# A change to a kernel

A Trainium2 kernel in raw Bass. Each change is traced through the code before it is run; then its result is given, and at the end why.

## The inputs

From the reference program:

~~~python
D_MODEL = 1024
BATCH = 1
SEQ = 512
DEPTH = 1
DEC_BATCH = 1
DEC_SEQ = 32
PAST_LEN = 128
CHUNK = 64
N_HEADS = D_MODEL // 128
HEAD_DIM = 64
V_DIM = 2 * HEAD_DIM
QK_WIDTH = N_HEADS * 2 * HEAD_DIM
V_WIDTH = N_HEADS * V_DIM
ROT_DIM = HEAD_DIM // 4
ROPE_THETA = 500000.0
ATTN_SCALE = HEAD_DIM ** -0.5
Q_BLOCK = 128
POOL_WINDOWS = (2, 4, 8, 16)
N_POOL_GROUPS = 4
POOL_WIDTH = D_MODEL // 2
POOL_GROUP_DIM = POOL_WIDTH // N_POOL_GROUPS
POOL_BUF = max(POOL_WINDOWS) - 1
N_EXPERT_GROUPS = 4
EXPERTS_PER_GROUP = 4
N_EXPERTS = N_EXPERT_GROUPS * EXPERTS_PER_GROUP
EXPERT_TOP_K = 2
EXPERT_HIDDEN = D_MODEL // 2
IN_WIDTH = POOL_WIDTH + 2 * QK_WIDTH + V_WIDTH + 2 * D_MODEL
IN_SPLITS = (POOL_WIDTH, POOL_WIDTH + QK_WIDTH, POOL_WIDTH + 2 * QK_WIDTH, POOL_WIDTH + 2 * QK_WIDTH + V_WIDTH)
RMS_EPS = 1e-6
kernel_name = 'hybrid_pool_diffattn_hiermoe_stream_step'
~~~

The reference program's inputs, by name, type and shape:

~~~text
x_prompt: float32 [1, 512, 1024]
x_sample: float32 [1, 32, 1024]
cache_k: float32 [1, 1, 128, 8, 128]
cache_v: float32 [1, 1, 128, 8, 128]
state_pool: float32 [1, 1, 15, 512]
norm_mix_g: float32 [1, 1024]
w_in: float32 [1, 1024, 5632]
b_gate: float32 [1, 2048]
lambda_q1: float32 [1, 64]
lambda_k1: float32 [1, 64]
lambda_q2: float32 [1, 64]
lambda_k2: float32 [1, 64]
subln_g: float32 [1, 128]
pool_w: float32 [1, 4, 128, 128]
pool_scale: float32 [1, 512]
w_pool_branch: float32 [1, 512, 1024]
w_attn_branch: float32 [1, 1024, 1024]
w_out: float32 [1, 1024, 1024]
norm_ffn_g: float32 [1, 1024]
w_router_group: float32 [1, 1024, 4]
b_router_group: float32 [1, 4]
w_router_expert: float32 [1, 4, 1024, 4]
b_router_expert: float32 [1, 4, 4]
w_expert_gate: float32 [1, 16, 1024, 512]
w_expert_up: float32 [1, 16, 1024, 512]
w_expert_down: float32 [1, 16, 512, 1024]
final_norm_g: float32 [1024]
~~~

## The kernel

This version passes the check below. Parts that the changes do not touch are left out, as marked.

~~~python
import math
from contextlib import ExitStack
import concourse.bass as bass
import numpy as np
from concourse import mybir
F32 = mybir.dt.float32
F32R = mybir.dt.float32r
I32 = mybir.dt.int32
ALU = mybir.AluOpType
ACT = mybir.ActivationFunctionType
AX = mybir.AxisListType
P = 128
D = 1024
KD = D // P
SEQ, DEC, PAST = 512, 32, 128
TOK = SEQ + DEC
HALF = TOK // 2
NT = 5
LAST = P - DEC
HEADS, HD, CHUNK = 8, 64, 64
POOLW, NG, GD, BUF = 512, 4, 128, 15
WINDOWS = (2, 4, 8, 16)
EPS = 1e-6
SCALE = HD ** -0.5
LAM_INIT = 0.8 - 0.6 * math.exp(-0.3 * 0)
ROT, THETA = 16, 500000.0
EXPERTS, EG, EPG, HID = 16, 4, 4, 512
# ... lines 28 to 30 left out
TILES_PER_EXPERT = -(-TOK // P)
ROWS = TILES_PER_EXPERT * EXPERTS
TILE_COLS = TILES_PER_EXPERT + 1
TAIL = 2
# ... lines 35 to 37 left out
SLOT = 1024
RA, S, RM = 4, 4, 24
C_ID, C_COS, C_SIN, C_INV, C_TRI, C_ONE = 0, 128, 288, 448, 508, 636
C_IOTA, C_VAL, C_LIST, C_STEP, C_TILE, C_NONE, C_SLOT, C_W = (
    764, 780, 785, 795, 799, 805, 806, 934)
def constants():
# ... lines 44 to 49 left out
    for col, f in ((C_COS, np.cos), (C_SIN, np.sin)):
# ... lines 51 to 54 left out
    c[:, C_TRI:C_TRI + P] = np.triu(np.ones((P, P)), 1)
    c[:, C_ONE:C_ONE + P] = 1.0
    c[:, C_IOTA:C_IOTA + EXPERTS] = np.arange(EXPERTS) - 99
    valid = np.ones((P, NT))
    valid[:LAST, 4] = 0
    c[:, C_VAL:C_VAL + NT] = valid
    tok = np.arange(NT * P).reshape(NT, P).T.astype(np.float32)
    tok[:, 4] = np.arange(SEQ - LAST, TOK)
    for k in range(2):
        c[:, C_LIST + NT * k:C_LIST + NT * (k + 1)] = valid * (2 * tok + k + 1)
    c[:, C_STEP:C_STEP + TILES_PER_EXPERT - 1] = P * np.arange(1, TILES_PER_EXPERT)
    c[:, C_TILE:C_TILE + TILE_COLS] = np.arange(TILE_COLS) % TILES_PER_EXPERT
    c[:, C_NONE] = NO_ROW + 1 + np.arange(P)
    c[:, C_SLOT:C_SLOT + P] = np.arange(P)
    return c
def build(nc, a, o):
    base0 = nc.sbuf_base
    base0 = (base0 + 63) // 64 * 64
    K = 1024
    ends = [0]
    def at(name, off, shape, dt=F32):
        n = int(np.prod(shape[1:])) * 4
        ends[0] = max(ends[0], off + n)
        return nc.alloc_sbuf_tensor_at(name, shape, dt, offset=base0 + off)
# ... lines 79 to 86 left out
    with ExitStack() as ctx:
        sem = lambda n: ctx.enter_context(nc.semaphore(n))
        wh = at("wh", 0, [P, S, SLOT], F32R)
        wl = at("wl", 16 * K, [P, S, SLOT], F32R)
        x = at("x", 32 * K, [P, NT, D])
        small = region(52 * K)
        cst = small("cst", [P, C_W])
        bg = small("bg", [P, 16])
# ... lines 95 to 100 stand in the diff
        warmed = small("warmed", [P, 1])
        rsx = small("rsx", [P, NT])
# ... lines 103 to 111 left out
        idi = small("idi", [P, ROWS + 2], I32)
        ydi = small("ydi", [P, ROWS + 2], I32)
        wr = small("wr", [P, KD, EG + EXPERTS])
        rb = small("rb", [P, EG + EXPERTS])
        idn = small("idn", [P, 2], I32)
# ... lines 117 to 123 left out
        HR = 58 * K + 64
# ... lines 125 to 150 left out
        r2 = region(HR)
        mh = r2("mh", [P, KD, TOK], F32R)
# ... lines 153 to 158 stand in the diff
        xh = r3("xh", [P, KD, P], F32R)
        xl = r3("xl", [P, KD, P], F32R)
        slot_hot = at("slot_hot", r3.pos[0], [P, 2, NT, P], F32R)
        hid = r3("hid", [P, HID])
        hsl = r3("hsl", [P, HID])
        hh = r3("hh", [P, 4, P], F32R)
        hl = r3("hl", [P, 4, P], F32R)
        item_w = at("item_w", r3.pos[0], [P, 2, 2, NT, TILE_COLS * EXPERTS], F32R)
# ... lines 167 to 175 left out
        mA = at("mA", 153 * K, [P, KD, TOK])
# ... lines 177 to 180 left out
        rawM = at("rawM", 99 * K, [P, RM, SLOT])
        r5 = region(195 * K)
        h2T = r5("h2T", [P, KD, P])
        lg = r5("lg", [P, NT, EG + EXPERTS])
        ra = [r5(f"ra{i}", [P, NT, EXPERTS]) for i in range(4)]
        chosen = r5("chosen", [P, 2, NT, EXPERTS])
        cum = r5("cum", [P, NT + 1, EXPERTS])
# ... lines 188 to 190 left out
        lv = r5("lv", [P, ROWS])
        lw = r5("lw", [P, ROWS])
        rt = r5("rt", [P, 16, NT])
        assert r5.pos[0] <= 203 * K, r5.pos[0]
        woh = [at(f"woh{i}", o * K, [P, 2, SLOT], F32R) for i, o in enumerate((99, 119))]
        wol = [at(f"wol{i}", o * K, [P, 2, SLOT], F32R) for i, o in enumerate((107, 127))]
        hb = at("hb", 187 * K, [P, 2, D])
# ... lines 198 to 202 left out
        gb = at("gb", 203 * K, [P, D])
# ... lines 204 to 210 left out
        ps = ctx.enter_context(nc.psum_tensor("ps", [P, 8, 512], F32))
        h2d = nc.dram_tensor("h2_rows", [TOK, D], F32, kind="Internal").ap()
        acc_rows = nc.dram_tensor("sum_rows", [TOK, D], F32, kind="Internal").ap()
        id_in, cst_in, w_small, x_in = sem("id_in"), sem("cst_in"), sem("w_small"), [sem(f"x_in{t}") for t in range(NT)]
        raw_in = [sem(f"raw_in{i}") for i in range(RA)]
        raw_h = [sem(f"raw_head{i}") for i in range(RA)]
        hi_done, lo_done, mm_done = sem("hi_done"), sem("lo_done"), sem("mm_done")
        dch, ach = sem("dve_chain"), sem("act_chain")
        ms_done, rt_done, xn_done, xt_mm, xt_hi, xt_lo = (sem(n) for n in (
            "ms_done", "root_done", "xn_done", "xt_mm", "xt_hi", "xt_lo"))
# ... lines 221 to 229 left out
        sq_done, cl_done, an_done, at_mm, at_hi, at_lo = sem("sq_done"), sem("clamp_done"), sem("an_done"), sem("at_mm"), sem("at_hi"), sem("at_lo")
        ab_sum, ab_hi, ab_lo, o_mm, o_ev = (sem(n) for n in (
            "ab_sum", "ab_hi", "ab_lo", "o_mm", "o_ev"))
        gb_in, h2_done, h2_mm, h2_ev, lg_mm, gd_done, ge_done, sel_done, pos_mm, hot_done, ls_mm, id_done, xg_clear = (
# ... lines 234 to 239 left out
        m_hi, m_lo, m_mm, p_go, xg_mm, xg_hi, xg_lo = (sem(n) for n in (
            "m_hi", "m_lo", "m_mm", "pool_go", "xg_mm", "xg_hi", "xg_lo"))
        si_done, hid_done, hid_mm, hid_hi, hid_lo, y_ev = (sem(n) for n in (
            "silu_done", "hid_done", "hid_mm", "hid_hi", "hid_lo", "y_ev"))
        g_in = [sem(f"gather_in{i}") for i in range(2)]
# ... lines 245 to 251 stand in the diff
        acc_in, wgt_done, lw_mm, lw_done = sem("acc_in"), sem("wgt_done"), sem("lw_mm"), sem("lw_done")
        y15_sum, rs15, y15_done = sem("last_sum"), sem("last_scale"), sem("last_done")
        g_ch, s_ch = sem("gather_copy"), sem("scatter_copy")
        id_m = cst[:, C_ID:C_ID + P]
        col = lambda t: slice(P * t, P * t + P) if t < 4 else slice(TOK - P, TOK)
        w_in = a["w_in"][0]
        def columns(w, c0, rows0, rows=4):
# ... lines 259 to 275 left out
        AB0 = GB0 + 8
        O0 = AB0 + 8
        NCH = O0 + 8
        LAST_ROWS, MAP = (next(j for j, (s, i, _) in enumerate(jobs) if (s, i) == v) for v in (("last", 0), ("pl", 1)))
        act_jobs = [j for j, (s, _, _) in enumerate(jobs) if s != "pA"]
        dve_jobs = [j for j, (s, _, _) in enumerate(jobs) if s in ("pl", "pA")]
# ... lines 282 to 290 stand in the diff
            return WH if n < GB0 else SLOT
        def later_source(n):
            if n < AB0:
# ... lines 294 to 308 left out
        new_k, new_v = o["new_k_prompt"][0, 0], o["new_v_prompt"][0, 0]
# ... lines 310 to 319 stand in the diff
            xp, xs = a["x_prompt"][0], a["x_sample"][0]
            sp.dma_start(x[:, 0, :], xp[0:P]).then_inc(x_in[0], 16)
            def load(n, src):
                if n >= RA:
                    sp.wait_ge(lo_done, n - RA + 1)
# ... lines 325 to 334 left out
            sp.dma_start(psc[:], a["pool_scale"][0].rearrange("(c p) -> p c", p=P), allow_slow_non_contiguous=True).then_inc(w_small, 16)
            sp.dma_start(sbg[:], a["subln_g"][0].rearrange("(p c) -> p c", c=1)).then_inc(w_small, 16)
            for i, n in enumerate(("lambda_q1", "lambda_k1", "lambda_q2", "lambda_k2")):
                sp.dma_start(lamv[:, i, :], a[n][0].partition_broadcast(P)).then_inc(w_small, 16)
            sp.dma_start(wr[:, :, 0:EG], a["w_router_group"][0].rearrange("(k p) g -> p k g", p=P)).then_inc(w_small, 16)
# ... lines 340 to 345 stand in the diff
                load(n, ws[n])
                if n == H0 - 1:
                    sp.wait_ge(ws_act, count(act_jobs, LAST_ROWS))
                    for k, dst in enumerate((o["new_pool_prompt"], o["new_pool_sample"])):
                        sp.dma_start(dst[0, 0], pst[P - BUF:P, k, :]).then_inc(out_done, 16)
# ... lines 351 to 396 left out
            def moe_load(slot, e, c):
                d = rawM[:, slot, :]
                if c < 8:
                    half, q = divmod(c, 4)
                    d = d.rearrange("p (k m n) -> p k m n", k=2, m=2)
                    for m in range(2):
                        src = moe_src[m][e, 2 * P * q:2 * P * (q + 1), 256 * half:256 * (half + 1)]
                        sp.dma_start(d[:, :, m, :], src.rearrange("(k p) n -> p k n", p=P)).then_inc(m_raw[slot], 16)
                else:
                    sp.dma_start(d, moe_src[2][e, P * (c - 8):P * (c - 7), :]).then_inc(m_raw[slot], 16)
            for n in range(O0, NCH):
                load(n, later_source(n))
            sp.wait_ge(ab_lo, 4)
            early = [4] + list(range(9, RM - 2))
# ... lines 411 to 427 stand in the diff
            def next_load(slot, e, c, n):
                sp.wait_ge(m_lo, n - RM + 1)
                sp.sem_inc(sp_go, 1)
# ... lines 431 to 437 left out
            with sp.If(more > 0):
                with sp.Fori(0, (ROWS - EXPERTS) // 2) as eh:
                    first = sp.snap((2 * eh) % EXPERTS)
# ... lines 441 to 450 left out
            for j, t in enumerate(FINAL):
                dst, r = (o["y_prompt"][0, t * P:(t + 1) * P], slice(0, P)) if t < 4 else (o["y_sample"][0], slice(LAST, P))
# ... lines 453 to 456 left out
            sp.wait_ge(y_out[1], 16 * pairs + Y0[1] + 16)
        @block.gpsimd
        def _(pool):
# ... lines 460 to 469 stand in the diff
                pool.tensor_copy(ydn[:, par:par + 1], idi[:, bass.ds(c, 1)]).then_inc(s_ch, 1)
                pool.wait_ge(s_ch, i + 1)
                pool.sem_inc(p_go, 1)
                pool.wait_ge(y_ev, 2 * i + 3)
                pool.sem_inc(p_go, 1)
                pool.wait_ge(y_out[1 - par], 16 * ip + Y0[1 - par] + 16 * par)
                pool.sem_inc(p_go, 1)
# ... lines 477 to 496 stand in the diff
            def pair(ip, ahead=None):
# ... lines 498 to 524 left out
            pool.indirect_dma_start(o["y_sample"][0], bass.IndirectOffsetOnAxis(ap=ids[:], axis=0),
                                    yb[:, 0, :], None, bounds_check=DEC - 1, oob_is_err=False).then_inc(y_out[1], 16)
        @block.scalar
        def _(act):
            def hi(n, w=None):
                if H0 <= n < GB0:
# ... lines 531 to 539 stand in the diff
                w = words(n)
                nc.scalar.activation(split_slot(n)[0][:, 0:w], rawA[:, n % RA, 0:w], ACT.Copy).then_inc(hi_done, 1)
            split = [0]
            def split_to(n):
                while split[0] <= n:
                    hi(split[0])
                    split[0] += 1
            def root(rows, t, scratch, done, src=x):
                roots[0] += 1
                nc.scalar.activation(scratch, src[rows, t, :], ACT.Square, accum_out=rsx[rows, t:t + 1]).then_inc(ach, 1)
                act.wait_ge(ach, roots[0])
                nc.scalar.activation(rsx[rows, t:t + 1], rsx[rows, t:t + 1], ACT.Sqrt, scale=1.0 / D,
                                     bias=eps[rows]).then_inc(done, 1)
            roots, every, warms = [0], slice(0, P), [0]
            def warm(function):
                warms[0] += 1
                if warms[0] > 1:
                    act.wait_ge(warm_chain, warms[0] - 1)
                nc.scalar.activation(warmed[:], eps[:], function).then_inc(warm_chain, 1)
# ... lines 559 to 582 left out
            nc.scalar.activation(U[:, :, BUF + SEQ:US], ps[:, 6, :].rearrange("p (g n) -> p g n", g=4)[:, :, 0:BUF],
# ... lines 584 to 590 stand in the diff
                b = 4 * (j % 2)
# ... lines 592 to 738 left out
            for t in range(NT):
# ... lines 740 to 742 left out
                nc.scalar.activation(hTh[:, :, c0:c0 + n0].rearrange("p (b k) n -> p b k n", b=2), v,
                                     ACT.Copy, scale=sbg[:, 0:1]).then_inc(at_hi, 1)
            split_to(AB0 + 3)
            for c in range(KD):
                if c == 0:
# ... lines 748 to 778 stand in the diff
                                     ps[:, 2:4, :].rearrange("p b (k n) -> p b k n", k=4), ACT.Copy).then_inc(xg_hi, 1)
            def item(ip, par, row=None, final=False):
# ... lines 781 to 810 left out
                act.wait_ge(y_out[par], Y0[par] + 16 * ip)
                act.wait_ge(lw_done, 1)
# ... lines 813 to 820 stand in the diff
            rows_hi(0, 0)
# ... lines 822 to 853 left out
        def _(dve):
            V = nc.vector
            links = [0]
            def link(ins, base=0):
                links[0] += 1
                ins.then_inc(dch, 1)
                dve.wait_ge(dch, base + links[0])
# ... lines 861 to 867 left out
            def split_to(n):
                while split[0] <= n:
                    lo(split[0])
                    split[0] += 1
# ... lines 872 to 894 left out
            for t in range(NT):
# ... lines 896 to 899 left out
                if t == 4:
# ... lines 901 to 913 stand in the diff
            def pool_steps():
# ... lines 915 to 1087 left out
            for t in range(NT + 1):
                if t:
                    dve.wait_ge(at_hi, t)
# ... lines 1091 to 1101 stand in the diff
                V.tensor_tensor(mA[:, 2 * m:2 * m + 2, :], mA[:, 2 * m:2 * m + 2, :], gt[:], ALU.add).then_inc(ab_sum, 1)
# ... lines 1103 to 1127 stand in the diff
                link(V.tensor_reduce(m, src, AX.X, ALU.max))
                link(V.tensor_tensor(scratch, src, bc(m, n), ALU.is_equal))
# ... lines 1130 to 1132 left out
            gmax, m1, m2 = rt[:, 0, :], rt[:, 1, :], rt[:, 2, :]
# ... lines 1134 to 1141 left out
            V.tensor_tensor(ra[1][:], ra[1][:], bc(cst[:, C_VAL:C_VAL + NT], EXPERTS), ALU.mult).then_inc(sel_done, 1)
            dve.wait_ge(sel_done, 1)
            link(V.tensor_copy(cum[:, 1, :], ra[1][:, 0, :]))
            for t in range(1, NT):
                ins = V.tensor_tensor(cum[:, t + 1, :], cum[:, t, :], ra[1][:, t, :], ALU.add)
# ... lines 1147 to 1154 stand in the diff
            V.tensor_tensor(oht[:, :, :, TAIL:], chosen[:, :, :, :EXPERTS - TAIL], kt(values, EXPERTS - TAIL), ALU.mult)
            link(V.tensor_tensor(oht[:, :, :, :TAIL], chosen[:, :, :, EXPERTS - TAIL:], kt(values, TAIL), ALU.mult))
# ... lines 1157 to 1167 left out
            for k in range(2):
                ins = V.tensor_tensor(slot_hot[:, k], pk[:, k].unsqueeze(2).broadcast_to([P, NT, P]),
                                      cst[:, C_SLOT:C_SLOT + P].unsqueeze(1).broadcast_to([P, NT, P]), ALU.is_equal)
# ... lines 1171 to 1176 stand in the diff
            link(V.tensor_tensor(rt[:, 4, :], rt[:, 4, :], rt[:, 3, :], ALU.mult))
            link(V.reciprocal(rt[:, 4, :], rt[:, 4, :]))
            link(V.tensor_copy(wgt[:, :, 0], rt[:, 4, :]))
# ... lines 1180 to 1189 stand in the diff
                                                 in0=item_hot[:, k].bitcast(F32).rearrange("p t j e -> p t (j e)"),
                                                 in1=w[:, :, k].unsqueeze(2).broadcast_to([P, NT, TILE_COLS * EXPERTS]),
                                                 op0=ALU.is_gt, op1=ALU.mult)
            ins.then_inc(wgt_done, 1)
            link(V.tensor_scalar(ids[:], ydi[:, ROWS - 1:ROWS], -2.0 * SEQ, None, ALU.add))
            V.tensor_scalar(ids[:], ids[:], 1, None, ALU.logical_shift_right).then_inc(ids_done, 1)
            def item(ip, par, final=False):
                i = 2 * ip + par
                n0 = 24 * ip + 12 * par
                def ahead(c):
                    if final and c >= 12:
# ... lines 1201 to 1207 stand in the diff
                for half in range(2):
                    hs = slice(256 * half, 256 * half + 256)
                    kk = slice(2 * half, 2 * half + 2)
# ... lines 1211 to 1224 left out
            def rows(i):
                dve.wait_ge(xg_hi, i + 1)
# ... lines 1227 to 1239 stand in the diff
                    item(ip, par)
            with dve.If(more > 0):
# ... lines 1242 to 1274 left out
        def _(pe):
            T = nc.tensor
            def three(out, sh, sl, mh_, ml_, start, stop, **kw):
                T.matmul(out, sh, mh_, start=start, stop=False, **kw)
                T.matmul(out, sh, ml_, start=False, stop=False, **kw)
                return T.matmul(out, sl, mh_, start=False, stop=stop, **kw)
# ... lines 1281 to 1491 left out
            for t in range(NT):
# ... lines 1493 to 1506 left out
                ins.then_inc(at_mm, 1)
            pe.wait_ge(at_lo, NT)
            for m in range(4):
# ... lines 1510 to 1548 stand in the diff
                     skip_group_check=True)
            pe.wait_ge(cum_done, 1)
            T.matmul(ps[:, 7, 0:NT * EXPERTS], ones, cum[:, 0:NT, :].rearrange("p t e -> p (t e)"), start=False, stop=True,
# ... lines 1552 to 1557 stand in the diff
                    ins = T.matmul(ps[:, 4, 0:ROWS], slot_hot[:, k, t, :],
# ... lines 1559 to 1571 stand in the diff
                for k in range(KD):
                    ins = T.transpose(ps[:, 2 + k // 4, P * (k % 4):P * (k % 4 + 1)], xg[:, par, P * k:P * k + P], id_m)
                ins.then_inc(xg_mm, 1)
            def item(ip, par, final=False):
                i = 2 * ip + par
                n0 = 24 * ip + 12 * par
                def up(c):
                    pe.wait_ge(m_lo, n0 + c + 1)
# ... lines 1580 to 1586 stand in the diff
                    pe.wait_ge(hid_done, 2 * i + half + 2)
# ... lines 1588 to 1590 left out
                def down(k, banks=(0, 1)):
                    c = 8 + k
# ... lines 1593 to 1599 stand in the diff
                pe.wait_ge(xg_lo, i + 1)
# ... lines 1601 to 1617 left out
            pe.sem_inc(m_mm, 1)
# ... lines 1619 to 1624 stand in the diff
            with pe.If(more > 0):
                with pe.Fori(EXPERTS // 2 - 1, ROWS // 2 - 1) as ip:
# ... lines 1627 to 1656 left out
~~~

## The check

Each version is built for the chip and then run in the instruction-level simulator with its race detector on. The run must end, and the outputs must be finite and agree with the reference within bounds. A version can fail by a data race, a semaphore race, a deadlock, NaN or inf, wrong values, a read of memory that it has not written, or a refusal by the build. The simulator fills memory that was never written with NaN and refuses most reads of bytes that still belong to an earlier tile. The race detector takes semaphore waits and drains, with what follows from them, as order. Queue order serves between TensorE's matmuls and transposes, except in the row-tile case below; on another engine it does not order a compute instruction's write after an earlier compute instruction's read, whatever the distance. It also counts as data races, when nothing orders them, two engines on one PSUM bank and 32-partition quadrant, reads included; two matmuls from different row tiles of one tiling mode into one bank and quadrant; and two Pool instructions in which different Q7 cores both read or both write the same 16 partitions, the cores being counted from each operand's start partition. A wait on an engine's compute instruction covers its earlier compute instructions. Most reads of SBUF or PSUM bytes last written under another tensor's name are refused, padding included.

## Change 1, to the kernel above

~~~diff
--- before.py
+++ after.py
@@ -95,6 +95,7 @@
         psc = small("psc", [P, NG])
         sbg = small("sbg", [P, 1])
         lamv = at("lamv", 98 * K, [P, 4, HD])
+        gk = at("gk", 97 * K, [P, KD])
         lame = small("lame", [P, 2])
         nlam = small("nlam", [P, 1])
         eps = small("eps", [P, 1])
@@ -153,6 +154,10 @@
         ml = r2("ml", [P, KD, TOK], F32R)
         rsq = at("rsq", r2.pos[0], [P, D])
         gt = r2("gt", [P, 2, TOK])
+        decm = r2("decm", [P, 2 * DEC * (KD + 1)], F32R)
+        decm_lo = decm[:, 2 * DEC:].rearrange("p (k n) -> p k n", k=KD)[:, :, 0:DEC]
+        decm_hi = decm[:, 2 * DEC:].rearrange("p (k n) -> p k n", k=KD)[:, :, DEC:2 * DEC]
+        ssx = r2("ssx", [P, NT, 2])
         assert r2.pos[0] <= 99 * K
         r3 = region(HR)
         xg = r3("xg", [P, 2, D])
@@ -245,7 +250,8 @@
         y_out = [sem(f"y_out{i}") for i in range(2)]
         Y0 = (3 * 16, 2 * 16)
         EXTRA = (ROWS - EXPERTS) // 2
-        LAST_SQUARES = 2 * NT + 3 + 1
+        LAST_SQUARES = 3 * NT + 3 + 1
+        eps_added, rs_last = sem("eps_added"), sem("rs_last")
         fy_in = [sem(f"fy_in{i}") for i in range(NT)]
         f_out, f_rt, f_done = (sem(n) for n in ("f_out", "f_root", "f_done"))
         ids_done = sem("ids_done")
@@ -282,9 +288,12 @@
         count = lambda js, j: sum(1 for v in js if v <= j)
         WH = 768
         FINAL = (0, 4, 1, 2, 3)
+        ORDER = (0, 1, 2, 4, 3)
+        LAST_TILE = ORDER[-1]
         HALVES = (slice(0, HD), slice(HD, P))
         X_BANKS, FIRST_SPLITS = (4, 0, 2, 6, 4), (-1, 0, 1, 2, 3)
         GATE_BLOCKS = {1: (2,), 3: (3,), 5: (4,)}
+        IDLE = (3, 2, 20, 12, 24, 0)
         def words(n):
             if n < H0:
                 return 512 if n == jobs[MAP][2][0] else SLOT
@@ -310,10 +319,13 @@
         new_ks, new_vs = o["new_k_sample"][0, 0], o["new_v_sample"][0, 0]
         moe_src = (a["w_expert_gate"][0], a["w_expert_up"][0], a["w_expert_down"][0])
         def split_slot(n):
-            if n < O0 + S:
+            if n < O0:
                 return wh[:, n % S, :], wl[:, n % S, :]
-            i, j = divmod(n - O0 - S, 2)
-            return woh[i][:, j, :], wol[i][:, j, :]
+            m, q = divmod(n - O0, 4)
+            if q < 2:
+                sl = (O0 + 2 * m + q) % S
+                return wh[:, sl, :], wl[:, sl, :]
+            return woh[m][:, q - 2, :], wol[m][:, q - 2, :]
         block = ctx.enter_context(nc.Block())
         @block.sync
         def _(sp):
@@ -340,6 +352,7 @@
             for g in range(EG):
                 sp.dma_start(wr[:, :, EG + EPG * g:EG + EPG * (g + 1)],
                              a["w_router_expert"][0, g].rearrange("(k p) e -> p k e", p=P)).then_inc(w_small, 16)
+            sp.dma_start(gk[:], a["norm_ffn_g"][0].rearrange("(k p) -> p k", p=P), allow_slow_non_contiguous=True).then_inc(w_small, 16)
             sp.dma_start(rb[:, 0:EG], a["b_router_group"][0].partition_broadcast(P)).then_inc(w_small, 16)
             sp.dma_start(rb[:, EG:20], a["b_router_expert"][0].rearrange("g e -> (g e)").partition_broadcast(P)).then_inc(w_small, 16)
             for n in range(4, H0):
@@ -411,17 +424,24 @@
             for s in early:
                 moe_load(s, s // 12, s % 12)
             sp.wait_ge(o_mm, NT)
-            for s in range(9):
+            for s in range(4):
+                moe_load(s, s // 12, s % 12)
+            def start_sums(i):
+                t = ORDER[i]
+                sp.wait_ge(o_ev, NT + i + 1)
+                dst, r = (acc_rows[t * P:(t + 1) * P], slice(0, P)) if t < 4 else (acc_rows[SEQ:TOK], slice(LAST, P))
+                sp.dma_start(dst, x[r, t, :]).then_inc(acc_in, 16)
+            for i in range(NT - 1):
+                start_sums(i)
+            sp.wait_ge(o_mm, 2 * NT)
+            for s in range(4, 9):
                 if s not in early:
                     moe_load(s, s // 12, s % 12)
+            start_sums(NT - 1)
             sp.wait_ge(h2_done, NT)
             sp.dma_start(gb[:], a["final_norm_g"].partition_broadcast(P)).then_inc(gb_in, 16)
-            for t in range(4):
-                sp.dma_start(acc_rows[t * P:(t + 1) * P], x[:, t, :]).then_inc(acc_in, 16)
-            sp.dma_start(acc_rows[SEQ:TOK], x[LAST:P, 4, :]).then_inc(acc_in, 16)
             for par in range(2):
                 sp.wait_ge(y_out[par], Y0[par])
-            sp.wait_ge(h2_mm, NT)
             for s in (RM - 2, RM - 1):
                 moe_load(s, 1, s % 12)
             sp.wait_ge(g_in[0], 16)
@@ -460,10 +480,11 @@
             def gather(i, par, c=None):
                 c = i if c is None else c
                 pool.tensor_copy(idn[:, par:par + 1], idi[:, bass.ds(c, 1)]).then_inc(g_ch, 1)
-                pool.wait_ge(g_ch, i + 1)
+                pool.wait_ge(g_ch, i - 1)
                 pool.sem_inc(p_go, 1)
-                pool.indirect_dma_start(xg[:, par, :], None, h2d[:, :],
-                                        bass.IndirectOffsetOnAxis(ap=idn[:, par:par + 1], axis=0),
+                fetch(par, idn[:, par:par + 1])
+            def fetch(par, rows):
+                pool.indirect_dma_start(xg[:, par, :], None, h2d[:, :], bass.IndirectOffsetOnAxis(ap=rows, axis=0),
                                         bounds_check=TOK - 1, oob_is_err=False).then_inc(g_in[par], 16)
             def scatter(i, ip, par, c=None):
                 c = i if c is None else c
@@ -477,20 +498,27 @@
                 pool.indirect_dma_start(acc_rows[:, :], bass.IndirectOffsetOnAxis(ap=ydn[:, par:par + 1], axis=0),
                                         yb[:, par, :], None, bounds_check=TOK - 1, oob_is_err=False,
                                         compute_op=ALU.add).then_inc(y_out[par], 16)
-            for t in range(NT):
-                pool.wait_ge(h2_done, t + 1)
+            for i, t in enumerate(ORDER):
+                if i == NT - 1:
+                    pool.wait_ge(y_out[i % 2], 16 * (i // 2))
+                    pool.sem_inc(p_go, 1)
+                    pool.wait_ge(rs_last, 1)
+                    pool.tensor_scalar(hb[:, i % 2, :], x[:, t, :], rsx[:, t:t + 1], None, ALU.mult).then_inc(xg_clear, 1)
+                    pool.wait_ge(xg_clear, 1)
+                    pool.tensor_tensor(hb[:, i % 2, :], hb[:, i % 2, :], gb[:], ALU.mult).then_inc(h2_done, 1)
+                pool.wait_ge(h2_done, i + 1)
                 if t < 4:
-                    pool.dma_start(h2d[t * P:(t + 1) * P], hb[:, t % 2, :]).then_inc(y_out[t % 2], 16)
+                    pool.dma_start(h2d[t * P:(t + 1) * P], hb[:, i % 2, :]).then_inc(y_out[i % 2], 16)
                 else:
-                    pool.dma_start(h2d[SEQ:TOK], hb[LAST:P, t % 2, :]).then_inc(y_out[t % 2], 16)
-            pool.wait_ge(o_mm, NT)
+                    pool.dma_start(h2d[SEQ:TOK], hb[LAST:P, i % 2, :]).then_inc(y_out[i % 2], 16)
+            pool.wait_ge(o_mm, 2 * NT)
             pool.memset(xg[:], 0.0).then_inc(xg_clear, 1)
-            pool.wait_ge(xg_clear, 1)
+            pool.wait_ge(xg_clear, 2)
             for par in range(2):
                 pool.wait_ge(y_out[par], Y0[par])
             pool.wait_ge(id_done, 1)
-            gather(0, 0)
-            gather(1, 1)
+            for par in range(2):
+                fetch(par, idi[:, par:par + 1])
             pool.wait_ge(acc_in, 16 * NT)
             pool.wait_ge(id_done, 1)
             more = pool.value_load(over[0:1, 0:1], min_val=0, max_val=1)
@@ -531,9 +559,13 @@
                     act.wait_ge(raw_h[n % RA], 32 * ((n - H0) // 4 + 1))
                 else:
                     act.wait_ge(*arrival(n))
-                if n >= O0 + S:
-                    act.wait_ge(at_mm, NT)
-                    if n >= O0 + S + 2:
+                if n >= O0:
+                    m, q = divmod(n - O0, 4)
+                    if q < 2:
+                        act.wait_ge(mm_done, O0 - 3 + 2 * m + q)
+                    elif m == 0:
+                        act.wait_ge(at_mm, NT)
+                    else:
                         act.wait_ge(mm_done, O0)
                 elif n >= S:
                     act.wait_ge(mm_done, n - S + 1)
@@ -584,7 +616,7 @@
                                  ACT.Copy).then_inc(st_ev, 1)
             act.wait_ge(lam_s, 1)
             nc.scalar.activation(lame[:], lame[:], ACT.Exp).then_inc(lam_e, 1)
-            act.wait_ge(w_small, 14 * 16)
+            act.wait_ge(w_small, 15 * 16)
             for j, (stage, i, chunks) in enumerate(jobs):
                 if chunks:
                     split_to(min(chunks[-1] + 3, H0 + 2))
@@ -748,31 +780,43 @@
                     act.wait_ge(gb_ev, KD)
                 nc.scalar.activation(gate[:, c, :], gate[:, c, :], ACT.Sigmoid, bias=bg[:, KD + c:KD + c + 1]).then_inc(gate_done, 1)
             for m in range(4):
-                split_to(AB0 + 2 * m + 4)
+                split_to(AB0 + 2 * m + (4 if m < 3 else 5))
                 act.wait_ge(ab_sum, m + 1)
                 nc.scalar.activation(mh[:, 2 * m:2 * m + 2, :], mA[:, 2 * m:2 * m + 2, :], ACT.Copy).then_inc(ab_hi, 1)
+            nc.scalar.activation(decm_hi, mA[:, :, SEQ:TOK], ACT.Copy).then_inc(ab_hi, 1)
             split_to(NCH - 1)
-            for t in range(NT):
-                act.wait_ge(o_ev, t + 1)
-                root(every, t, rsq[:], rt_done)
-                act.wait_ge(h2_mm, t + 1)
-                if t:
-                    act.wait_ge(lg_mm, t)
-                else:
-                    act.wait_ge(lo_done, NCH)
-                nc.scalar.activation(h2T[:].rearrange("p (b k) n -> p b k n", b=2),
-                                     ps[:, 4:6, :].rearrange("p b (k n) -> p b k n", k=4), ACT.Copy).then_inc(h2_ev, 1)
-            act.wait_ge(gd_done, 1)
-            nc.scalar.activation(rt[:, 8:13, :], rt[:, 8:13, :], ACT.Exp).then_inc(ge_done, 1)
-            warm(ACT.Silu)
             def m_hi_split(n, par, c, rnd, first=False):
                 slot = 12 * par + c
                 act.wait_ge(m_raw[slot], (32 if c < 8 else 16) * (rnd + 1))
                 if first:
-                    act.wait_ge(o_mm, NT)
+                    act.wait_ge(o_mm, NT if c < 2 else 2 * NT)
                 else:
                     act.wait_ge(m_mm, n - S + 2)
-                nc.scalar.activation(wh[:, c % S, :], rawM[:, slot, :], ACT.Copy).then_inc(m_hi, 1)
+                nc.scalar.activation(wh[:, (c + 1) % S, :], rawM[:, slot, :], ACT.Copy).then_inc(m_hi, 1)
+            for s in range(2 * NT):
+                m, i = divmod(s, NT)
+                t, hs = ORDER[i], slice(512 * m, 512 * m + 512)
+                act.wait_ge(o_ev, s + 1)
+                roots[0] += 1
+                nc.scalar.activation(rsq[:, 512 * (s % 2):512 * (s % 2) + 512], x[:, t, hs], ACT.Square, scale=D ** -0.5,
+                                     accum_out=ssx[:, t, m:m + 1]).then_inc(ach, 1)
+                act.wait_ge(h2_mm, s + 1)
+                if s >= 2:
+                    act.wait_ge(lg_mm, s - 1)
+                elif s == 0:
+                    act.wait_ge(lo_done, NCH)
+                nc.scalar.activation(h2T[:, 4 * (s % 2):4 * (s % 2) + 4, :],
+                                     ps[:, 4 + s % 2, :].rearrange("p (k n) -> p k n", k=4), ACT.Copy).then_inc(h2_ev, 1)
+                if m:
+                    act.wait_ge(ach, roots[0])
+                    act.wait_ge(eps_added, 1)
+                    nc.scalar.activation(rsx[:, t:t + 1], ssx[:, t, 1:2], ACT.Sqrt, bias=ssx[:, t, 0:1]).then_inc(rt_done, 1)
+                if s in (NT + 1, NT + 2):
+                    m_hi_split(s - NT - 1, 0, s - NT - 1, 0, first=True)
+            m_hi_split(2, 0, 2, 0, first=True)
+            act.wait_ge(gd_done, 1)
+            nc.scalar.activation(rt[:, 8:13, :], rt[:, 8:13, :], ACT.Exp).then_inc(ge_done, 1)
+            warm(ACT.Silu)
             def rows_hi(i, par):
                 act.wait_ge(xg_mm, i + 1)
                 nc.scalar.activation(xh[:].rearrange("p (b k) n -> p b k n", b=2),
@@ -813,8 +857,6 @@
                 for b in range(2):
                     nc.scalar.activation(yb[:, par, 512 * b:512 * b + 512], ps[:, 5 + b, :], ACT.Copy,
                                          scale=lw[:, row]).then_inc(y_ev, 1)
-            for c in range(3):
-                m_hi_split(c, 0, c, 0, first=True)
             act.sem_inc(y_ev, 1)
             act.wait_ge(id_done, 1)
             more = act.value_load(over[0:1, 0:1], min_val=0, max_val=1)
@@ -901,13 +943,14 @@
                     V.tensor_tensor(dec_lo.rearrange("p (b k) n -> p b k n", b=2), v, oh, ALU.subtract)
                 V.tensor_tensor(ol, v, oh, ALU.subtract).then_inc(xt_lo, 1)
                 split_to(FIRST_SPLITS[t])
-            dve.wait_ge(w_small, 14 * 16)
+            dve.wait_ge(w_small, 15 * 16)
             for i in range(2):
                 ins = V.scalar_tensor_tensor(out=lamv[:, 2 * i, :], in0=lamv[:, 2 * i, :], scalar=1.0,
                                              in1=lamv[:, 2 * i + 1, :], op0=ALU.mult, op1=ALU.mult,
                                              accum_out=lame[:, i:i + 1])
             ins.then_inc(lam_s, 1)
             V.tensor_scalar(sbg[:], sbg[:], 1.0 - LAM_INIT, None, ALU.mult)
+            V.tensor_tensor(wr[:], wr[:], gk[:].unsqueeze(2).broadcast_to([P, KD, EG + EXPERTS]), ALU.mult)
             dve.wait_ge(lam_e, 1)
             V.scalar_tensor_tensor(out=nlam[:], in0=lame[:, 1:2], scalar=-LAM_INIT, in1=lame[:, 0:1],
                                    op0=ALU.add, op1=ALU.subtract).then_inc(lam_done, 1)
@@ -1091,11 +1134,12 @@
                     v, oh, ol = rows_lo(t - 1, 2 * ((t - 1) % 4))
                     V.scalar_tensor_tensor(out=ol, in0=v, scalar=sbg[:, 0:1], in1=oh, op0=ALU.mult,
                                            op1=ALU.subtract).then_inc(at_lo, 1)
+            V.memset(decm[:, 0:2 * DEC].bitcast(F32), 0.0)
             for m in range(4):
                 b = 4 * (m % 2)
                 acc = ps[:, b:b + 4, 0:HALF].rearrange("p (c h) n -> p c h n", c=2)
                 four = lambda r: r.rearrange("p c (h n) -> p c h n", h=2)
-                split_to(AB0 + 2 * m + 4)
+                split_to(AB0 + 2 * m + (4 if m < 3 else 5))
                 dve.wait_ge(mm_done, AB0 + 2 * m + 2)
                 dve.wait_ge(gate_done, 2 * m + 2)
                 link(V.tensor_tensor(four(gt[:]), acc, four(gate[:, 2 * m:2 * m + 2, :]), ALU.mult))
@@ -1103,25 +1147,55 @@
                 dve.wait_ge(ab_hi, m + 1)
                 V.tensor_tensor(ml[:, 2 * m:2 * m + 2, :], mA[:, 2 * m:2 * m + 2, :],
                                 mh[:, 2 * m:2 * m + 2, :].bitcast(F32), ALU.subtract).then_inc(ab_lo, 1)
+            dve.wait_ge(ab_hi, 5)
+            dve.wait_ge(ab_lo, 4)
+            V.tensor_copy(decm_lo, ml[:, :, SEQ:TOK].bitcast(F32)).then_inc(ab_lo, 1)
             split_to(NCH - 1)
+            def add_half(s):
+                m, i = divmod(s, NT)
+                t, hs = ORDER[i], slice(512 * m, 512 * m + 512)
+                dve.wait_ge(o_mm, s + 1)
+                if t < 4:
+                    V.tensor_tensor(x[:, t, hs], ps[:, s % 4, :], x[:, t, hs], ALU.add).then_inc(o_ev, 1)
+                else:
+                    link(V.tensor_tensor(x[LAST:P, t, hs], ps[2 * DEC:LAST, s % 4, :], x[LAST:P, t, hs], ALU.add))
+                    V.tensor_tensor(x[LAST:P, t, hs], ps[LAST:P, s % 4, :], x[LAST:P, t, hs], ALU.add).then_inc(o_ev, 1)
+            def normal_rows(i):
+                t = ORDER[i]
+                dve.wait_ge(o_ev, NT + i + 1)
+                dve.wait_ge(rt_done, NT + 2 + i)
+                if i == NT - 1:
+                    V.reciprocal(rsx[:, t:t + 1], rsx[:, t:t + 1]).then_inc(rs_last, 1)
+                    return
+                link(V.reciprocal(rsx[:, t:t + 1], rsx[:, t:t + 1]))
+                if i >= 2:
+                    dve.wait_ge(y_out[i % 2], 16 * (i // 2))
+                V.scalar_tensor_tensor(out=hb[:, i % 2, :], in0=x[:, t, :], scalar=rsx[:, t:t + 1], in1=gb[:],
+                                       op0=ALU.mult, op1=ALU.mult).then_inc(h2_done, 1)
+            def m_lo_split(c):
+                dve.wait_ge(m_hi, c + 1)
+                sl = (c + 1) % S
+                V.tensor_tensor(wl[:, sl, :], rawM[:, c, :], wh[:, sl, :].bitcast(F32), ALU.subtract).then_inc(m_lo, 1)
+            for s in range(NT):
+                add_half(s)
+            V.memset(cum[:, 0, :], 0.0)
+            dve.wait_ge(ach, 2 * NT)
+            V.tensor_scalar(ssx[:, :, 0], ssx[:, :, 0], EPS, None, ALU.add).then_inc(eps_added, 1)
             dve.wait_ge(gb_in, 32)
-            for t in range(NT):
-                dve.wait_ge(o_mm, t + 1)
-                link(V.tensor_tensor(x[:, t, :].rearrange("p (b n) -> p b n", b=2), ps[:, 2 * (t % 2):2 * (t % 2) + 2, :],
-                                     x[:, t, :].rearrange("p (b n) -> p b n", b=2), ALU.add))
-                dve.sem_inc(o_ev, 1)
-                dve.wait_ge(rt_done, NT + 2 + t)
-                link(V.reciprocal(rsx[:, t:t + 1], rsx[:, t:t + 1]))
-                if t >= 2:
-                    dve.wait_ge(y_out[t % 2], 16 * (t // 2))
-                    dve.wait_ge(h2_mm, t - 1)
-                V.scalar_tensor_tensor(out=hb[:, t % 2, :], in0=x[:, t, :], scalar=rsx[:, t:t + 1], in1=gb[:],
-                                       op0=ALU.mult, op1=ALU.mult).then_inc(h2_done, 1)
-            V.memset(cum[:, 0, :], 0.0)
-            dve.wait_ge(lg_mm, NT)
+            for i in range(NT):
+                if i == NT - 1:
+                    normal_rows(i - 1)
+                add_half(NT + i)
+                if 1 <= i < NT - 1:
+                    normal_rows(i - 1)
+                if 2 <= i < 4:
+                    m_lo_split(i - 2)
+            normal_rows(NT - 1)
+            dve.wait_ge(lg_mm, 2 * NT)
+            dve.wait_ge(rs_last, 1)
             bc = lambda r, n: r.unsqueeze(2).broadcast_to([P, NT, n])
-            link(V.tensor_tensor(lg[:], ps[:, 6, 0:NT * 20].rearrange("p (t n) -> p t n", t=NT),
-                                 rb[:].unsqueeze(1).broadcast_to([P, NT, 20]), ALU.add))
+            link(V.tensor_tensor(lg[:], ps[:, 6, 0:NT * 20].rearrange("p (t n) -> p t n", t=NT), bc(rsx[:], 20), ALU.mult))
+            link(V.tensor_tensor(lg[:], lg[:], rb[:].unsqueeze(1).broadcast_to([P, NT, 20]), ALU.add))
             iota = cst[:, C_IOTA:C_IOTA + EXPERTS].unsqueeze(1).broadcast_to([P, NT, EXPERTS])
             gl, el = lg[:, :, 0:EG], lg[:, :, EG:20]
             def first_max(src, n, m, onehot, scratch):
@@ -1147,8 +1221,6 @@
                 if t < NT - 1:
                     link(ins)
             ins.then_inc(cum_done, 1)
-            V.tensor_tensor(rt[:, 8:12, :].rearrange("p g t -> p t g"), gl, bc(gmax, EG), ALU.subtract)
-            V.tensor_tensor(rt[:, 12, :], m2, m1, ALU.subtract).then_inc(gd_done, 1)
             kt = lambda r, n: r.unsqueeze(3).broadcast_to([P, 2, NT, n])
             row = lambda c, n: cst[:, c:c + n].unsqueeze(1).unsqueeze(1).broadcast_to([P, 2, NT, n])
             values = cst[:, C_LIST:C_LIST + 2 * NT].rearrange("p (k t) -> p k t", k=2)
@@ -1171,6 +1243,12 @@
                 ins.then_inc(hot_done, 1)
             link(V.tensor_reduce(rt[:, 7, 0:1], ps[:, 7, 80:96], AX.X, ALU.max))
             V.tensor_scalar(over[:], rt[:, 7, 0:1], float(P), None, ALU.is_gt)
+            V.tensor_tensor(rt[:, 8:12, :].rearrange("p g t -> p t g"), gl, bc(gmax, EG), ALU.subtract)
+            V.tensor_tensor(rt[:, 12, :], m2, m1, ALU.subtract).then_inc(gd_done, 1)
+            dve.wait_ge(ls_mm, 1)
+            link(V.tensor_scalar(lv[:], ps[:, 4, 0:ROWS], 0.5, cst[:, C_NONE:C_NONE + 1], ALU.is_lt, ALU.mult))
+            link(V.scalar_tensor_tensor(out=ydi[:, 0:ROWS], in0=ps[:, 4, 0:ROWS], scalar=-1.0, in1=lv[:], op0=ALU.add, op1=ALU.add))
+            V.tensor_scalar(idi[:, 0:ROWS], ydi[:, 0:ROWS], 1, None, ALU.logical_shift_right).then_inc(id_done, 1)
             dve.wait_ge(ge_done, 1)
             link(V.tensor_reduce(rt[:, 3, :], rt[:, 8:12, :].rearrange("p g t -> p t g"), AX.X, ALU.add))
             link(V.tensor_scalar(rt[:, 4, :], rt[:, 12, :], 1.0, None, ALU.add))
@@ -1180,10 +1258,6 @@
             link(V.tensor_tensor(wgt[:, :, 1], rt[:, 4, :], rt[:, 12, :], ALU.mult))
             link(V.tensor_copy(wgh[:], wgt[:]))
             link(V.tensor_tensor(wgl[:], wgt[:], wgh[:].bitcast(F32), ALU.subtract))
-            dve.wait_ge(ls_mm, 1)
-            link(V.tensor_scalar(lv[:], ps[:, 4, 0:ROWS], 0.5, cst[:, C_NONE:C_NONE + 1], ALU.is_lt, ALU.mult))
-            link(V.scalar_tensor_tensor(out=ydi[:, 0:ROWS], in0=ps[:, 4, 0:ROWS], scalar=-1.0, in1=lv[:], op0=ALU.add, op1=ALU.add))
-            V.tensor_scalar(idi[:, 0:ROWS], ydi[:, 0:ROWS], 1, None, ALU.logical_shift_right).then_inc(id_done, 1)
             for part, w in ((0, wgh[:].bitcast(F32)), (1, wgl[:])):
                 for k in range(2):
                     ins = V.scalar_tensor_tensor(out=item_w[:, part, k], scalar=0.5,
@@ -1201,7 +1275,8 @@
                         return
                     slot = (12 * par + c) % RM
                     dve.wait_ge(m_hi, n0 + c + 1)
-                    V.tensor_tensor(wl[:, c % S, :], rawM[:, slot, :], wh[:, c % S, :].bitcast(F32),
+                    sl = (c + 1) % S
+                    V.tensor_tensor(wl[:, sl, :], rawM[:, slot, :], wh[:, sl, :].bitcast(F32),
                                     ALU.subtract).then_inc(m_lo, 1)
                 for c in range(3, 7):
                     ahead(c)
@@ -1227,13 +1302,11 @@
                 V.tensor_tensor(xl[:].rearrange("p (b k) n -> p b k n", b=2),
                                 ps[:, 2:4, :].rearrange("p b (k n) -> p b k n", k=4),
                                 xh[:].bitcast(F32).rearrange("p (b k) n -> p b k n", b=2), ALU.subtract).then_inc(xg_lo, 1)
-            for c in range(3):
-                dve.wait_ge(m_hi, c + 1)
-                V.tensor_tensor(wl[:, c, :], rawM[:, c, :], wh[:, c, :].bitcast(F32), ALU.subtract).then_inc(m_lo, 1)
+            m_lo_split(2)
             dve.sem_inc(hid_done, 1)
+            rows(0)
             dve.wait_ge(lw_mm, 1)
             V.tensor_copy(lw[:], ps[:, 4, ROWS:2 * ROWS]).then_inc(lw_done, 1)
-            rows(0)
             more = dve.value_load(over[0:1, 0:1], min_val=0, max_val=1)
             with dve.Fori(0, EXPERTS // 2 - 1) as ip:
                 for par in range(2):
@@ -1510,39 +1583,60 @@
                 if m >= 2:
                     pe.wait_ge(ab_lo, m - 1)
                 stationary([AB0 + 2 * m, AB0 + 2 * m + 1], 4 * (m % 2), hTh, hTl, 0, KD - 1)
-            def turn_rows(t):
-                pe.wait_ge(h2_done, t + 1)
-                if t:
-                    pe.wait_ge(h2_ev, t)
-                for k in range(KD):
-                    ins = T.transpose(ps[:, 4 + k // 4, P * (k % 4):P * (k % 4 + 1)], hb[:, t % 2, P * k:P * k + P], id_m)
+            def turn_half(s):
+                m, i = divmod(s, NT)
+                t = ORDER[i]
+                pe.wait_ge(o_ev, s + 1)
+                if s >= 2:
+                    pe.wait_ge(h2_ev, s - 1)
+                for k in range(4):
+                    ins = T.transpose(ps[:, 4 + s % 2, P * k:P * k + P], x[:, t, 512 * m + P * k:512 * m + P * k + P], id_m)
                 ins.then_inc(h2_mm, 1)
-            def logits(t):
-                pe.wait_ge(h2_ev, t + 1)
-                for k in range(KD):
-                    ins = T.matmul(ps[:, 6, 20 * t:20 * t + 20], h2T[:, k, :], wr[:, k, :], start=(k == 0), stop=(k == KD - 1))
+            def logits_half(s):
+                m, i = divmod(s, NT)
+                t = ORDER[i]
+                pe.wait_ge(h2_ev, s + 1)
+                for k in range(4):
+                    ins = T.matmul(ps[:, 6, 20 * t:20 * t + 20], h2T[:, 4 * (s % 2) + k, :], wr[:, 4 * m + k, :],
+                                   start=m == k == 0, stop=m == 1 and k == 3, skip_group_check=True)
                 ins.then_inc(lg_mm, 1)
-            for t in range(NT):
-                if t >= 2:
-                    pe.wait_ge(o_ev, t - 1)
-                    turn_rows(t - 2)
-                for m in range(2):
-                    for q in range(4):
-                        n = O0 + 4 * m + q
-                        if t == 0:
-                            pe.wait_ge(lo_done, n + 1)
+            def idle_products(n, bank, one, many):
+                for _ in range(n):
+                    T.matmul(ps[:, bank, :], one, many, start=True, stop=True)
+            chunk = (wh[:, 0, 0:P], wl[:, 0, 0:512])
+            slots = (slot_hot[:, 1, 0, :], slot_hot[:, 0, 0:4, :].rearrange("p t n -> p (t n)"))
+            for s in range(2 * NT):
+                m, i = divmod(s, NT)
+                t, bank = ORDER[i], ps[:, s % 4, :]
+                if s >= 4:
+                    pe.wait_ge(o_ev, s - 3)
+                if s == NT - 2:
+                    pe.wait_ge(ab_lo, 5)
+                for q in range(4):
+                    n = O0 + 4 * m + q
+                    if i == 0:
+                        pe.wait_ge(lo_done, n + 1)
+                        if m == 0:
                             pe.wait_ge(ab_lo, max(3, q + 1))
-                        h, l = split_slot(n)
-                        for kk in range(2):
-                            wc = slice(512 * kk, 512 * kk + 512)
-                            ins = three(ps[:, 2 * (t % 2) + m, :], mh[:, 2 * q + kk, col(t)], ml[:, 2 * q + kk, col(t)],
-                                        h[:, wc], l[:, wc], q == kk == 0, q == 3 and kk == 1)
-                    if m == 0 and t >= 2:
-                        logits(t - 2)
+                    h, l = split_slot(n)
+                    for j in (2 * q, 2 * q + 1):
+                        wc = slice(512 * (j % 2), 512 * (j % 2) + 512)
+                        if t < 4:
+                            ins = three(bank, mh[:, j, col(t)], ml[:, j, col(t)], h[:, wc], l[:, wc], j == 0, j == KD - 1)
+                        else:
+                            both = decm[:, 2 * DEC * j:2 * DEC * j + P]
+                            T.matmul(bank, both, h[:, wc], start=j == 0, stop=False)
+                            ins = T.matmul(bank, both, l[:, wc], start=False, stop=j == KD - 1)
+                    if q == 1 and s:
+                        turn_half(s - 1)
                 ins.then_inc(o_mm, 1)
-            for t in (NT - 2, NT - 1):
-                turn_rows(t)
-                logits(t)
+                if s:
+                    logits_half(s - 1)
+            idle_products(IDLE[0], 2, *chunk)
+            turn_half(2 * NT - 1)
+            idle_products(IDLE[1], 2, *chunk)
+            logits_half(2 * NT - 1)
+            idle_products(IDLE[2], 2, *chunk)
             pe.wait_ge(sel_done, 1)
             ones, tri = cst[:, C_ONE:C_ONE + P], cst[:, C_TRI:C_TRI + P]
             T.matmul(ps[:, 7, 0:NT * EXPERTS], tri, ra[1][:].rearrange("p t e -> p (t e)"), start=True, stop=False,
@@ -1552,6 +1646,7 @@
                      skip_group_check=True)
             T.matmul(ps[:, 7, NT * EXPERTS:(NT + 1) * EXPERTS], ones, cum[:, NT, :], start=True, stop=True,
                      skip_group_check=True).then_inc(pos_mm, 1)
+            idle_products(IDLE[3], 2, *chunk)
             for k in range(2):
                 pe.wait_ge(hot_done, k + 1)
                 for t in range(NT):
@@ -1559,13 +1654,7 @@
                                    item_hot[:, k, t].rearrange("p j e -> p (j e)")[:, TAIL:TAIL + ROWS],
                                    start=(k == t == 0), stop=(k == 1 and t == NT - 1))
             ins.then_inc(ls_mm, 1)
-            pe.wait_ge(wgt_done, 1)
-            for part in range(2):
-                for k in range(2):
-                    for t in range(NT):
-                        ins = T.matmul(ps[:, 4, ROWS:2 * ROWS], slot_hot[:, k, t, :], item_w[:, part, k, t, TAIL:TAIL + ROWS],
-                                       start=(part == k == t == 0), stop=(part == k == 1 and t == NT - 1))
-            ins.then_inc(lw_mm, 1)
+            idle_products(IDLE[4], 2, *slots)
             def gathered(ip, par, i):
                 pe.wait_ge(g_in[par], 16 * (ip + 1))
                 pe.wait_ge(xg_lo, i)
@@ -1580,7 +1669,7 @@
                     for kk in range(2):
                         k = 2 * (c % 4) + kk
                         wc = slice(512 * kk, 512 * kk + 512)
-                        ins = three(ps[:, c // 4, :], xh[:, k, :], xl[:, k, :], wh[:, c % S, wc], wl[:, c % S, wc],
+                        ins = three(ps[:, c // 4, :], xh[:, k, :], xl[:, k, :], wh[:, (c + 1) % S, wc], wl[:, (c + 1) % S, wc],
                                     k == 0, k == KD - 1)
                     ins.then_inc(m_mm, 1)
                 def turn_hidden(half):
@@ -1593,7 +1682,7 @@
                     pe.wait_ge(m_lo, n0 + c + 1)
                     for b in banks:
                         wc = slice(512 * b, 512 * b + 512)
-                        ins = three(ps[:, 5 + b, :], hh[:, k, :], hl[:, k, :], wh[:, c % S, wc], wl[:, c % S, wc],
+                        ins = three(ps[:, 5 + b, :], hh[:, k, :], hl[:, k, :], wh[:, (c + 1) % S, wc], wl[:, (c + 1) % S, wc],
                                     k == 0, k == 3)
                     if not (final and k == 2):
                         ins.then_inc(m_mm, 1)
@@ -1619,6 +1708,14 @@
             pe.wait_ge(id_done, 1)
             more = pe.value_load(over[0:1, 0:1], min_val=0, max_val=1)
             gathered(0, 0, 0)
+            pe.wait_ge(wgt_done, 1)
+            for part in range(2):
+                for k in range(2):
+                    for t in range(NT):
+                        ins = T.matmul(ps[:, 4, ROWS:2 * ROWS], slot_hot[:, k, t, :], item_w[:, part, k, t, TAIL:TAIL + ROWS],
+                                       start=(part == k == t == 0), stop=(part == k == 1 and t == NT - 1))
+            ins.then_inc(lw_mm, 1)
+            idle_products(IDLE[5], 7, *slots)
             with pe.Fori(0, EXPERTS // 2 - 1) as ip:
                 for par in range(2):
                     item(ip, par)
~~~

### Trace

1. Hunks in order.
- `gk` at 97K, [P, 8].
- `decm` [P, 576], its `decm_lo`/`decm_hi` views, and `ssx` [P, 5, 2], all in r2.
- `LAST_SQUARES` becomes 3*NT+4; new semaphores `eps_added`, `rs_last`.
- `ORDER`, `IDLE`; `split_slot` remapped for chunks from O0.
- SP: `gk` load; expert loads split around `o_mm`; sums started per tile; the `h2_mm` wait dropped.
- Pool: `fetch`; the last tile normalised on Pool, with `xg_clear` and `h2_done`.
- ACT: waits in `hi`; `decm_hi` copy; half-row loop; weight slot shifted to (c+1)%S.
- DVE: `wr` scaled by `gk`; `decm` zero and `decm_lo`; `add_half`, `normal_rows`; logits scaled by `rsx`; id block moved up.
- PE: half-row output products, decode tile through `decm`, idle products, weight-list products moved.

2. r2 space. HR = 59,456. `mh` and `ml` are 8*544*4 = 17,408 each, giving 94,272. `gt` is 4,352, giving 98,624. `decm` is 2,304, giving 100,928. `ssx` is 40, giving about 100,968. The limit 99K is 101,376. The sum fits, even rounded up to 64 bytes.
`decm` covers 98,624 to 100,928, which contains `gk` (99,328) and part of `lamv` (100,352). Both are read by DVE in the prologue, and the `decm` writers come long after: ACT's copy follows `act.wait_ge(ab_sum, m + 1)`, a DVE increment. What else lives near 97K early is in left-out lines.

3. `w_small` count. Printed increments: psc, sbg, four lamv, one group router, four expert routers, two rb make 13. One more (bg, left out) would make the old 14, and `gk` makes 15. Both printed waits become 15*16. The `wr` multiply follows that wait, and PE reads `wr` only after later DVE increments.

4. Is the decode operand completely written? `both = decm[:, 64j:64j+128]`. For j=0, columns 0–63 are the memset and 64–127 are lo_0, hi_0. For j=7, columns 448–575 end exactly at 576. Output partitions 64–95 get lo*w and 96–127 get hi*w. `add_half` adds `ps[2 * DEC:LAST]` and then `ps[LAST:P]`, each with one PSUM input, joined by `link`. PE waits `ab_lo` 5 at s=3, the first use (ORDER[3] = 4). DVE waits `ab_hi` 5 before `decm_lo`, so PE has both halves. The arithmetic is right.

5. The new read `nc.scalar.activation(decm_hi, mA[:, :, SEQ:TOK], ACT.Copy).then_inc(ab_hi, 1)` reads `mA`. Who overwrites `mA`, and after which wait? `mA` is at 153K for 17,408 bytes, to 170K. `rawM` is at 99K with 4K slots, so slot 13 is 151K–155K, slot 14 is 155K–159K, and slot 17 is 167K–171K. `mA` lies under slots 13 to 17.
Row k's columns SEQ:TOK are at `mA` bytes 2176k+2048 to 2176k+2176. For k=0 that is 2048–2176, starting at 155K: slot 14. For k=7 it is 17,280–17,408, in slot 17.

6. SP's writer: `early = [4] + list(range(9, RM - 2))` is 4, 9…21, thus 14 to 17 among them, and `for s in early: moe_load(s, s // 12, s % 12)` has no wait inside. Its guard is the unchanged `sp.wait_ge(ab_lo, 4)`.
The fourth `ab_lo` is DVE's `ml` subtraction at m=3, behind `dve.wait_ge(ab_hi, m + 1)` = 4. ACT's fourth `ab_hi` is the `mh` copy at m=3. The `decm_hi` copy is the next ACT instruction and increments `ab_hi` to 5.
So `ab_lo` = 4 implies `ab_hi` ≥ 4, but not 5. The DVE wait that covers the new read, `dve.wait_ge(ab_hi, 5)`, leads to the fifth `ab_lo`, which SP does not await there.

7. Could an earlier SP wait supply the order? Before it, `for n in range(O0, NCH): load(n, ...)` waits `lo_done` ≥ n-RA+1; at n = NCH-1 = O0+7 that is O0+4, chunks through O0+3. ACT splits through AB0+2*3+5 = AB0+11 = O0+3 at m=3, before the `mh` copy and before `decm_hi`. DVE splits the same chunks before its m=3 work. Hence these loads need nothing past `decm_hi`; chunks O0+4 onward come after it.
`moe_load` prints only DMA starts. In the other direction, ACT waits on no `m_raw` before `decm_hi`. The DMA write of slots 14–17 and ACT's read of `mA` are therefore unordered. Before this change the last printed readers of `mA` were the `mh` copy and the `ml` subtraction, both covered by `ab_lo` 4.

8. Remaining places. `h2_done`: DVE makes 1 to 4, Pool makes the fifth after its own wait for 4, so every wait has one meaning. Pool writes `hb[:, 0]` after `y_out[0]` ≥ 32, the DMAs of i=0 and i=2. It reads `x[:, 3]` and `rsx` after `rs_last`. The two Pool operations are separated by `xg_clear` 1, and the memset then raises it to 2, which Pool awaits after it.

9. `rawM` slots 22 and 23 cover `hb` at 187K. The dropped `h2_mm` wait goes with PE no longer reading `hb`; `y_out` at 48 and 32 covers the DMA readers.

10. Squares: `dve.wait_ge(ach, 2 * NT)` needs NT earlier squares plus five. The earlier count is in left-out lines; LAST_SQUARES growing by NT is consistent with it, though it does not prove it. Progress holds: ACT's square at s=4 precedes its later waits, and `eps_added` is only awaited from s=5.

11. Banks: products at s use s%4 after `o_ev` ≥ s-3; transposes use 4+s%2 after `h2_ev` ≥ s-1; logits use bank 6. Idle products in bank 2 start after `turn_half(8)` waited `o_ev` 9, so DVE's read of bank 2 at s=6 is over. The bank 7 idle call, whose count `IDLE[5]` is 0, follows `id_done`, which comes after the `over` reads. None of these collides.

12. Weighing. The unordered pair of steps 5–7 follows wholly from printed lines and holds on every schedule, because no semaphore path links ACT's `decm_hi` copy to SP's early loads. Should the DMA land first, the values would also be wrong, but the detector sees the missing order either way. The uncertain `ach` count ranks below it. The forecast is a data race on SBUF, between ACT's read of `mA[:, :, SEQ:TOK]` and the DMA into `rawM` slots 14 to 17.

Verdict before the run: it fails with a data race (chance of passing: 5 in 100).

### Result

The version failed with a data race.

~~~text
RaceCondition: Single-core race (core 0)
WRITE(rawM_130) without proper synchronization with prior op READ(mA_125) which is Activation instruction #466, but this WRITE is only synchronized with Activation instructions through #465. The current op is SDMA packets on HWDGE queue of SP (qSPDynamicHW) engines 0,1,2,3,4,5,6,7,8,9,10,11,12,13,14,15 (#188 on engine 0).
Prior Instruction I-2045 : ACT Activation out=[dt.float32r@decm_107_set+96:[[576, 128], [64, 8], [1, 32]]] in=[dt.float32@mA_125_set+512:[[4352, 128], [544, 8], [1, 32]], 0, 1, 0] func=ActivationFunctionType.Copy  update:S[ab_hi]++1
Current Instruction I-429 :  SP DMACopy out=[dt.float32@rawM_130_set+14336:[[24576, 128], [512, 2], [1, 256]]] in=[dt.float32@in_w_expert_gate_set+786432:[[512, 128], [65536, 2], [1, 256]]] queue=qSPDynamicHW mode=Copy oob_is_err=True cce_op=AluOpType.bypass single_packet=False ant_dge_precooked=True  update:S[m_raw14]+=16
~~~

## Trying a fix

Steps 5 to 7 found this: Activation instruction #466 is the `decm_hi` read of mA_125, the WRITE is the DMA into rawM_130 slot 14, and SP's `sp.wait_ge(ab_lo, 4)` reaches only #465. SP must await the fifth `ab_lo`, which DVE gives after `ab_hi` 5.

~~~diff
--- before.py
+++ after.py
@@ -420,5 +420,5 @@
             for n in range(O0, NCH):
                 load(n, later_source(n))
-            sp.wait_ge(ab_lo, 4)
+            sp.wait_ge(ab_lo, 5)
             early = [4] + list(range(9, RM - 2))
             for s in early:
~~~

The fifth `ab_lo` comes from `decm_lo`, behind `dve.wait_ge(ab_hi, 5)`, so all early loads, slots 13 to 17 included, follow the `decm_hi` read. Neither ACT nor DVE awaits an expert load before that point, so no cycle arises. The main remaining risk is a fault hidden behind this one, such as `dve.wait_ge(ach, 2 * NT)`, whose base count is in left-out lines, or an early user of the bytes under `gk`. The repair itself looks complete. Chance of passing: 77 in 100.

The patched version gave wrong values.

~~~text
output 0 (1, 512, 1024): relative error 1.071e-01 (under 2e-2 is asked for); farthest at (0, 68, 317): -2.285338878631592 for -3.0772337913513184
output 1 (1, 32, 1024): relative error 1.203e-01 (under 2e-2 is asked for); farthest at (0, 29, 807): 1.0559041500091553 for 0.133918896317482
output 2 (1, 1, 512, 8, 128): relative error 2.368e-06 (under 2e-2 is asked for); farthest at (0, 0, 85, 6, 39): -3.9270169734954834 for -3.927043914794922
output 3 (1, 1, 512, 8, 128): relative error 2.365e-06 (under 2e-2 is asked for); farthest at (0, 0, 256, 7, 89): -4.575344085693359 for -4.575375556945801
output 4 (1, 1, 15, 512): relative error 2.372e-06 (under 2e-2 is asked for); farthest at (0, 0, 9, 233): -3.360339403152466 for -3.3603599071502686
output 5 (1, 1, 32, 8, 128): relative error 2.728e-06 (under 2e-2 is asked for); farthest at (0, 0, 17, 6, 102): -4.001084327697754 for -4.001105308532715
[cut]
~~~

### A second try, on top of the first

The race is gone; wrong values that it hid now show. Outputs 0 and 1 are off by 1.071e-01 and 1.203e-01, outputs 2 to 5 agree, and the rest is cut: the part after the caches is wrong. `logits_half` keeps five sums open in bank 6, and `start=m == k == 0` sets the start flag for each tile in the first pass. As the Trainium skill's PSUM page has it, such a matmul clears the written-bits of the whole bank. The start at s=4, for tile 3, thus clears those of tiles 0, 1, 2 and 4. In the second pass their first products overwrite, losing rows 0 to 511 of the contraction, so routing is wrong; only tile 3 adds. One start, at s=0 and k=0, suffices: the other columns find clear bits and overwrite once.

~~~diff
--- before.py
+++ after.py
@@ -1599,5 +1599,5 @@
                 for k in range(4):
                     ins = T.matmul(ps[:, 6, 20 * t:20 * t + 20], h2T[:, 4 * (s % 2) + k, :], wr[:, 4 * m + k, :],
-                                   start=m == k == 0, stop=m == 1 and k == 3, skip_group_check=True)
+                                   start=s == k == 0, stop=m == 1 and k == 3, skip_group_check=True)
                 ins.then_inc(lg_mm, 1)
             def idle_products(n, bank, one, many):
~~~

After the single start, every tile's first product writes its own 20 columns and all later ones add; no printed write enters bank 6 between s=0 and s=9. Group checking is already skipped on this line by the change. No wait, count or space changes. What remains is a further value fault, such as left-out lines overwriting `gmax`, `m1` or `m2` before the moved subtractions; that seems less likely than this one, which alone explains the wrong routing. Chance of passing: 91 in 100.

The patched version passed the check.

The patched version passed, with both patches in; it was not run on a chip. The pass bears out the single start in bank 6 and the wait for the fifth `ab_lo`. Both patches cure their faults and keep the half-row order; the early loads only start after `decm_lo`, later than the `decm_hi` read alone requires. The forecast's doubt about `gmax`, `m1` and `m2` rested on left-out lines.

## Why change 1 failed

Two rules decide the case. The first comes from the check's race detector: a wait orders only what its counted increments imply. Before the change the last printed readers of `mA` were the fourth `mh` copy and `ml` subtraction, both covered by `ab_lo` 4. The Trainium skill's architecture overview says that engines run in parallel and that unsynchronised access to the same memory is a real hazard, so a chip could put expert weights into the decode operand. How often that would happen was not measured.

The second is the skill's PSUM rule on the start flag, which clears the written-bits of the whole bank in the 32-partition quadrants that the product writes, here all four, and not only those of its own columns. Before the change `logits(t)` finished all eight products of a tile before the next tile's start, so a cleared bit cost nothing. Splitting each sum into two passes removed that protection.

The trace in hindsight. The forecast was right about the race. Steps 5 to 7 decided it: the address overlap, then `ab_lo` = 4 implying only `ab_hi` 4.

Step 11 was incomplete. It closed with "None of these collides" and tested only engine conflicts, not whether the sums left open in bank 6 survive each other's start flags. The run of the first patch showed the wrong values that follow, and step 12 did not weigh them.

Step 10's `ach` count rests on left-out lines; the patched version passes with that wait unchanged, so the count serves. Step 3's fourteenth `w_small` increment is settled by the first run already: the racing ACT read comes after `act.wait_ge(w_small, 15 * 16)` in ACT's own stream, so that wait was met.

To carry over. When a change adds a last read of a buffer whose bytes a later DMA reuses, check that what the DMA's issuer awaits implies that the new read has finished, not just the previous last reader. When it splits PSUM sums into passes, check that no product with the start flag falls in a bank and 32-partition quadrant where another sum has begun and still has products to add.
